# A change to a kernel

A Trainium2 kernel in raw Bass. Each change is traced through the code before it is run; then its result is given, and at the end why.

## The inputs

From the reference program:

~~~python
D_MODEL = 2048
BATCH = 1
SEQ = 256
DEPTH = 2
HEAD_DIM = 128
N_ATTN_HEADS = D_MODEL // (2 * HEAD_DIM)
N_CONV_GROUPS = D_MODEL // (2 * HEAD_DIM)
D_ATTN = N_ATTN_HEADS * HEAD_DIM
D_CONV = N_CONV_GROUPS * HEAD_DIM
D_MIX = D_ATTN + D_CONV
D_IN = 3 * D_ATTN + 3 * D_CONV
SPLIT_POINTS = (D_ATTN, 2 * D_ATTN, 3 * D_ATTN, 3 * D_ATTN + D_CONV, 3 * D_ATTN + 2 * D_CONV)
D_FF = 4 * D_MODEL
CONV_WIDTH = 3
DILATED_CONFIGS = ((128, 1), (512, 4), (2048, 16))
BAND_BLOCK = 128
ROPE_THETA = 10000.0
DEEPNORM_ALPHA = (2 * DEPTH) ** 0.25
DEEPNORM_BETA = (8 * DEPTH) ** -0.25
MOD_SCALE = 0.1
LN_EPS = 1e-5
RMS_EPS = 1e-6
NEG_INF = -1e30
kernel_name = "hymba_dilated_attn_shortconv_deepnorm_adaln"
_drawn_inputs = setup_inputs
def setup_inputs(seed: int = 0) -> dict:
    key = jax.random.key(seed)
    ks = jax.random.split(key, 16)
    f32 = jnp.float32
    col_scale = jnp.ones((D_IN,), f32).at[2 * D_ATTN:3 * D_ATTN].set(DEEPNORM_BETA)
    return {
        "x": jax.random.normal(ks[0], (BATCH, SEQ, D_MODEL), f32),
        "c": jax.random.normal(ks[1], (BATCH, D_MODEL), f32),
        "w_in": jax.random.normal(ks[2], (DEPTH, D_MODEL, D_IN), f32) * (D_MODEL ** -0.5) * col_scale,
        "conv_w": jax.random.normal(ks[3], (DEPTH, CONV_WIDTH, D_CONV), f32) * (CONV_WIDTH ** -0.5),
        "mix_norm_g": 1.0 + 0.02 * jax.random.normal(ks[4], (DEPTH, D_MIX), f32),
        "w_out": jax.random.normal(ks[5], (DEPTH, D_MIX, D_MODEL), f32) * (D_MIX ** -0.5) * DEEPNORM_BETA,
        "w_mod": jax.random.normal(ks[6], (DEPTH, D_MODEL, 6 * D_MODEL), f32) * (D_MODEL ** -0.5) * MOD_SCALE,
        "b_mod": 0.01 * jax.random.normal(ks[7], (DEPTH, 6 * D_MODEL), f32),
        "ln1_g": 1.0 + 0.02 * jax.random.normal(ks[8], (DEPTH, D_MODEL), f32),
        "ln1_b": 0.01 * jax.random.normal(ks[9], (DEPTH, D_MODEL), f32),
        "w_ff1": jax.random.normal(ks[10], (DEPTH, D_MODEL, D_FF), f32) * (D_MODEL ** -0.5) * DEEPNORM_BETA,
        "w_ff2": jax.random.normal(ks[11], (DEPTH, D_FF, D_MODEL), f32) * (D_FF ** -0.5) * DEEPNORM_BETA,
        "ln2_g": 1.0 + 0.02 * jax.random.normal(ks[12], (DEPTH, D_MODEL), f32),
        "ln2_b": 0.01 * jax.random.normal(ks[13], (DEPTH, D_MODEL), f32),
    }
def setup_inputs(seed=0):
    import zlib
    import numpy as np
    out = dict(_drawn_inputs(seed))
    spreads = {}
    factors = {'mix_norm_g': 5.493, 'ln1_b': 3.199, 'ln2_b': 3.284}
    for name, (base, spread) in spreads.items():
        noise = np.random.default_rng([zlib.crc32(name.encode()), seed]).standard_normal(out[name].shape)
        drawn = base * np.exp(spread * noise) if base else spread * noise
        out[name] = __import__('jax').numpy.asarray(drawn.astype(out[name].dtype))
    for name, factor in factors.items():
        out[name] = (out[name] * factor).astype(out[name].dtype)
    return out
~~~

## The kernel

This version passes the check below. Parts that the changes do not touch are left out, as marked.

~~~python
from contextlib import ExitStack
import numpy as np
import concourse.bass as bass
from concourse import mybir
F32 = mybir.dt.float32
F32R = mybir.dt.float32r
ALU = mybir.AluOpType
ACT = mybir.ActivationFunctionType
AX_X = mybir.AxisListType.X
P = 128
D = 2048
SEQ = 256
T = SEQ // P
DEPTH = 2
HEADS = 8
FF = 4 * D
# ... lines 17 to 19 left out
KC = D // P
GK = 2
GROUPS = KC // GK
NCOL = 512
GW = GK * NCOL
AHEAD = 4
RAW = 4
MODS = 4
U_IN = (6 * D // 2) // NCOL
U_OUT = D // NCOL
U_MIX = U_IN + U_OUT
BLOCKS = FF // D
U_LAYER = U_MIX + 2 * BLOCKS * (D // NCOL)
SLAB = 1024
# ... lines 34 to 46 stand in the diff
HEAD_AT = [[[27 + 2 * h for h in range(4)], [44 + 2 * h for h in range(4)]],
           [[20 + 2 * h for h in range(4)], [44 + 2 * h for h in range(4)]]]
O_AT = [[43, 59], [35, 59]]
Z_AT = [66, 90]
# ... lines 51 to 64 stand in the diff
def start_order(p):
    q, i = divmod(p, START_LABELS)
    return i // GK, GK * q + i % GK
def transpose_jobs():
    at, n = {}, 0
    def add(name, count):
        nonlocal n
        at[name] = n
        n += count
    for layer in range(DEPTH):
        modded = layer < DEPTH - 1
        if layer == 0:
            for q in range(START_SLABS):
                add(("start turn", 2 * q), 1)
                add(("start", q), 1)
# ... lines 80 to 106 stand in the diff
    JOB = transpose_jobs()
    ctx = ExitStack()
    with ctx:
        def sb(name, shape, dt=F32):
            return ctx.enter_context(nc.sbuf_tensor(name, shape, dt))
        def sem(name):
            return ctx.enter_context(nc.semaphore(name))
# ... lines 114 to 116 left out
        u_hi = sb("u_hi", [P, KC, SEQ], F32R)
        u_lo = sb("u_lo", [P, KC, SEQ], F32R)
        m_hi = sb("m_hi", [P, KC, SEQ], F32R)
        m_lo = sb("m_lo", [P, KC, SEQ], F32R)
        xt = sb("xt", [P, T, D])
        gate = sb("gate", [P, D])
        mod_raw = sb("mod_raw", [P, MODS, SLAB])
        mod_acc = sb("mod_acc", [P, 2, SLAB])
        utmp = sb("utmp", [P, 2, 2 * SEQ])
        Z = sb("Z", [P, 8200])
        start_raw = Z[:, 0:8 * SLAB].rearrange("p (s n) -> p s n", n=SLAB)
        hid = Z[:, 1024:2048].rearrange("p (t n) -> p t n", t=T)
        lngb = Z[:, 4096:8192].rearrange("p (s a n) -> p s a n", s=4, a=2)
        acc = Z[:, 4096:8192].rearrange("p (t n) -> p t n", t=T)
        S = Z[:, 0:768].rearrange("p (s n) -> p s n", s=2)
        PT = Z[:, 768:1536].rearrange("p (s n) -> p s n", s=2)
        rtmp = Z[:, 1536:2048]
        A = Z[:, 2048:3072].rearrange("p (t n) -> p t n", t=T)
        B = Z[:, 3072:4096].rearrange("p (t n) -> p t n", t=T)
# ... lines 136 to 141 left out
        idn = sb("idn", [P, P])
# ... lines 143 to 149 left out
        mod_col = sb("mod_col", [P, SLABS * SC])
        mod_b = sb("mod_b", [P, SLABS * SC])
# ... lines 152 to 171 left out
        banks = [ctx.enter_context(nc.psum_tensor(f"bank{i}", [P, NCOL], F32)) for i in range(8)]
        pacc = [banks[0:2], banks[2:4]]
        tb = banks[4:6]
        sbank, obank = banks[6], banks[7]
        small_in = sem("small_in")
        x_in = [sem(f"x_in{q}") for q in range(START_SLABS)]
        raw_in = [sem(f"raw_in{j}") for j in range(RAW)]
# ... lines 179 to 184 stand in the diff
        pair_used = sem("pair_used")
# ... lines 186 to 189 left out
        acc_read = [sem(f"acc_read{i}") for i in range(2)]
        t_done = sem("t_done")
        t_read = [sem(f"t_read{i}") for i in range(2)]
# ... lines 193 to 212 left out
        hid_ready = sem("hid_ready")
# ... lines 214 to 217 left out
        block = ctx.enter_context(nc.Block())
# ... lines 219 to 226 stand in the diff
        def _(sp):
            small = [(idn[:], ident), (cs[:], cos), (sn[:], sin), (msk[:], mask), (mod_b[:], b_mod),
                     (mixg[:], mix_g), (cw[:], conv_w), (cc_in[:], cond_c), (lnc[:], ln_cols)]
            for dst, src in small:
                sp.dma_start(dst, src).then_inc(small_in, 16)
# ... lines 232 to 285 left out
        def _(act):
            step = [0]
            def sync(ins):
                ins.then_inc(act_step, 1)
                step[0] += 1
                act.wait_ge(act_step, step[0])
# ... lines 292 to 296 left out
            def ahead(unit, j):
                prepare(unit + (j + AHEAD) // GROUPS, (j + AHEAD) % GROUPS)
            def split(n, slot, job, bank, dst, chunk, affine=None):
                wait_job(act, job)
                if affine is None:
                    act.wait_ge(split_ready, n - 1)
                    nc.scalar.activation(utmp[:, slot, :], tb[bank][:], ACT.Copy).then_inc(t_read[bank], 1)
                else:
                    if not (isinstance(n, int) and n < 2):
                        act.wait_ge(split_ready, n - 1)
                    for c in range(2):
                        scale, bias = affine(chunk + c)
                        ins = nc.scalar.activation(utmp[:, slot, c * SEQ:(c + 1) * SEQ],
                                                   tb[bank][:, c * SEQ:(c + 1) * SEQ], ACT.Identity,
                                                   bias=bias, scale=scale)
                    ins.then_inc(t_read[bank], 1)
            def split_high(read, slot, bank, dst, chunk):
                act.wait_ge(t_read[bank], read)
                nc.scalar.activation(dst[:, chunk:chunk + 2, :], utmp[:, slot, :], ACT.Copy).then_inc(split_hi, 1)
# ... lines 316 to 328 left out
            def load_gate_bias(row):
                act.dma_start(gate[:], b_rows[row:row + 1, :].to_broadcast([P, D])).then_inc(gate_in, 16)
            def normalise(fill, s):
                if s == 0:
                    act.wait_ge(norm_ready, fill)
                sl = xt[:, 0, s * NCOL:(s + 1) * NCOL]
                nc.scalar.activation(sl, sl, ACT.Identity, bias=nmu[:, 0:1], scale=rst[:, 0:1]).then_inc(xhat_ready, 1)
            def deviation(n):
                act.wait_ge(var_ready, n + 1)
                nc.scalar.activation(sd[:], ve[:], ACT.Sqrt).then_inc(sd_ready, 1)
# ... lines 339 to 346 stand in the diff
                normalise(fill, 2)
                fill_job(fill, 2)
                fill_job(fill, 3)
                for j in range(GROUPS):
# ... lines 351 to 356 left out
                    side(j)
            def start_fill(q):
# ... lines 359 to 371 stand in the diff
                def side(u, j):
# ... lines 373 to 459 left out
                for u in range(U_MIX):
                    if u == 0 and layer:
                        fill_unit(2 * layer, base, lambda j: side(0, j))
                    else:
                        for j in range(GROUPS):
                            ahead(base + u, j)
                            side(u, j)
# ... lines 467 to 519 stand in the diff
            nc.scalar.activation(nsn[:], sn[:], ACT.Copy, scale=-1.0).then_inc(cond_exp, 1)
            for j in range(AHEAD):
# ... lines 522 to 531 left out
        def _(dve):
            step = [0]
            def sync(ins):
                ins.then_inc(dve_step, 1)
                step[0] += 1
                dve.wait_ge(dve_step, step[0])
# ... lines 538 to 541 left out
            def ahead(unit, j):
                prepare(unit + (j + AHEAD) // GROUPS, (j + AHEAD) % GROUPS)
            def mod_step(n, k, par, src, arrived, count):
                dve.wait_ge(arrived, count[1])
                a = mod_acc[:, par, :]
                if k == 0:
                    ins = nc.vector.tensor_scalar(a, src, cond[:, 0:1], None, ALU.mult)
                else:
                    dve.wait_ge(mod_used, count[0])
# ... lines 551 to 572 stand in the diff
                    job = job0 + i
                    wait_job(dve, job)
                    sl = slice(half * SLAB + i * NCOL, half * SLAB + (i + 1) * NCOL)
                    nc.vector.scalar_tensor_tensor(out=gate[:, sl], in0=tb[job % 2][:], scalar=1.0, in1=gate[:, sl],
                                                   op0=ALU.add, op1=ALU.add).then_inc(t_read[job % 2], 1)
            def split_low(n, src, hi, lo, chunk):
                dve.wait_ge(split_hi, n + 1)
                nc.vector.tensor_tensor(lo[:, chunk:chunk + 2, :], src, hi[:, chunk:chunk + 2, :].bitcast(F32),
                                        ALU.subtract).then_inc(split_ready, 1)
            def utmp_pair(slot):
                return utmp[:, slot, :].rearrange("p (c n) -> p c n", c=2)
# ... lines 584 to 586 left out
            def root(n, width):
# ... lines 588 to 591 left out
                sync(nc.vector.scalar_tensor_tensor(out=nt[:, w], in0=nt[:, w], scalar=-0.5, in1=ve[:, w],
# ... lines 593 to 606 stand in the diff
                nc.vector.scalar_tensor_tensor(out=nmu[:], in0=mv[:, :, 0], scalar=-1.0, in1=rst[:, 0:T],
                                               op0=ALU.mult, op1=ALU.mult).then_inc(norm_ready, 1)
# ... lines 609 to 620 left out
            def gain(fill, s):
# ... lines 622 to 626 left out
                sl = slice(s * NCOL, (s + 1) * NCOL)
                for t in range(T):
                    ins = nc.vector.tensor_tensor(xt[:, t, sl], xt[:, t, sl], lngb[:, s, 0, :], ALU.mult)
                sync(ins)
# ... lines 631 to 638 stand in the diff
                for i in range(4):
                    fill_low(fill, i)
                for j in range(GROUPS):
                    ahead(unit, j)
# ... lines 643 to 651 stand in the diff
            def start_mods(n, k0, count):
                for k in range(k0, k0 + count):
                    q = n * KC + k
# ... lines 655 to 661 stand in the diff
                nc.vector.tensor_scalar(u_scale[:, sl], mod_col[:, q * SC + 4:(q + 1) * SC], 1.0, None,
                                        ALU.add).then_inc(start_ready, 1)
# ... lines 664 to 676 left out
            def residual(unit, par, s, alpha):
                dve.wait_ge(pair_used, 8 * unit + 8)
                sl = slice(s * NCOL, (s + 1) * NCOL)
                for t in range(T):
                    pr = pacc[par][t]
                    ins = nc.vector.tensor_tensor(pr[:], pr[:], gate[:, sl], ALU.mult)
                sync(ins)
                for t in range(T):
                    ins = nc.vector.scalar_tensor_tensor(out=xt[:, t, sl], in0=xt[:, t, sl], scalar=alpha,
                                                         in1=pacc[par][t][:], op0=ALU.mult, op1=ALU.add)
                ins.then_inc(acc_read[par], 1)
                dve.wait_ge(acc_read[par], unit // 2 + 1)
                for t in range(T):
                    ins = nc.vector.bn_stats(stats[:, t, s, :], xt[:, t, sl])
                sync(ins)
            def mixer(layer):
# ... lines 693 to 707 stand in the diff
# ... lines 708 to 753 left out
                        if p == R_AT[g]:
                            for i in range(2):
# ... lines 756 to 763 left out
                                ins.then_inc(t_read[job % 2], 1)
                            for i in range(2):
                                n = SPLITS * layer + 12 + 2 * g + i
# ... lines 767 to 773 stand in the diff
                def rotate(p, u):
                    dve.wait_ge(pair_used, 8 * base + p + 1)
# ... lines 776 to 824 left out
                for u in range(U_MIX):
                    if u == 0 and layer:
                        fill_unit(2 * layer, base, lambda j: side(0, j))
                    else:
                        for j in range(GROUPS):
# ... lines 830 to 835 left out
                            ahead(base + u, j)
# ... lines 837 to 897 stand in the diff
                if s == 0:
                    u = U_LAYER * layer + U_MIX + 8 * (BLOCKS - 1)
                    dve.wait_ge(acc_read[(u - 1) % 2], (u - 1) // 2 + 1)
                for t in range(T):
                    ins = nc.vector.tensor_tensor(acc[:, t, sl], acc[:, t, sl], gate[:, sl], ALU.mult)
                sync(ins)
# ... lines 904 to 910 stand in the diff
# ... lines 911 to 926 left out
            dve.wait_ge(norm_ready, 2 * DEPTH)
            for s in range(4):
                normalise(s)
# ... lines 930 to 943 stand in the diff
# ... lines 944 to 946 left out
                    for t in range(T):
                        o = acc_pair[t][:]
                        tok = slice(t * P, (t + 1) * P)
                        nc.tensor.matmul(o, hi[:, k, tok], wh, start=(k == 0), stop=False)
# ... lines 951 to 991 stand in the diff
                ins.then_inc(t_done, 1)
            def start_fill(q):
                pe.wait_ge(x_in[q], 16)
                for i in range(2):
# ... lines 996 to 1002 stand in the diff
                    unit, j = start_order(p)
# ... lines 1004 to 1016 left out
            def fill_unit(fill, unit, side):
                fill_slice(fill, 0)
                fill_slice(fill, 1)
# ... lines 1020 to 1041 stand in the diff
                            pe.wait_ge(rope_ready, 4 * layer + 2 * g + which + 1)
                            for i in range(2):
                                src = B if (layer, g, which) == (0, 0, 1) else A
# ... lines 1045 to 1111 left out
                        if p == R_AT[g]:
                            pe.wait_ge(rms_ready, 2 * layer + g + 1)
                            for i in range(2):
# ... lines 1115 to 1121 left out
                                ins.then_inc(t_done, 1)
                if layer == 0:
                    start_units(side)
                for u in range(START_UNITS if layer == 0 else 0, U_MIX):
# ... lines 1126 to 1177 stand in the diff
                mixer(layer)
# ... lines 1179 to 1195 left out
def kernel(x, c, w_in, conv_w, mix_norm_g, w_out, w_mod, b_mod, ln1_g, ln1_b, w_ff1, w_ff2, ln2_g, ln2_b):
# ... lines 1197 to 1202 left out
    w_mod, b_mod = np.array(w_mod), np.array(b_mod)
    cols = np.arange(2 * D).reshape(2, START_SLABS, NCOL).transpose(1, 0, 2).reshape(-1)
# ... lines 1205 to 1210 left out
    arrays = {
# ... lines 1212 to 1216 left out
        "w_ff1": _groups(np.asarray(w_ff1)),
# ... lines 1218 to 1224 stand in the diff
        "ln2_g": np.asarray(ln2_g), "ln2_b": np.asarray(ln2_b),
# ... lines 1226 to 1237 left out
~~~

## The check

Each version is built for the chip and then run in the instruction-level simulator with its race detector on. The run must end, and the outputs must be finite and agree with the reference within bounds. A version can fail by a data race, a semaphore race, a deadlock, NaN or inf, wrong values, a read of memory that it has not written, or a refusal by the build. The simulator fills memory that was never written with NaN and refuses most reads of bytes that still belong to an earlier tile.

## Change 1, to the kernel above

~~~diff
--- before.py
+++ after.py
@@ -34,13 +34,27 @@
 SC = SLAB // P
 SLABS = DEPTH * 6 * D // SLAB
 START_SLABS = 2 * D // SLAB
-MIX_SLABS = 6
-MIX_MOD_AT = [([17] * 4 + [p for p in range(18, 8 * 16) if p % 8 != 7])[:MIX_SLABS * KC],
-              [8 * u + j for u in range(1, 16) for j in range(7) if j != 3 or u >= 9][:MIX_SLABS * KC]]
-FF_MOD_AT = (1, 3, 4, 6)
+MIX_SLABS = (6, 4)
+FF_SLABS = (8, 2)
+MIXER_AT = [8 * U_LAYER * layer for layer in range(DEPTH)]
+FF_AT = [8 * (U_LAYER * layer + U_MIX) for layer in range(DEPTH)]
+FF_UNITS = 8 * BLOCKS
+def mod_positions():
+    mixer0 = ([17] * 4 + [p for p in range(18, 8 * U_MIX) if p % 8 != 7])[:MIX_SLABS[0] * KC]
+    ff0 = sorted([8 * w + j for w in range(1, FF_UNITS - 1) for j in (1, 3, 4, 6)]
+                 + [8 * w + 7 for w in (1, 2, 3, 9, 10, 11, 17, 18)])
+    mixer1 = sorted([8 * u + j for u in range(1, 15) for j in (0, 2, 4, 6)]
+                    + [8 * u + 1 for u in (1, 2, 3, 9, 10, 11, 12, 13)])
+    ff1 = sorted([8 * w + 4 for w in range(1, 25)] + [8 * w + 1 for w in range(1, 9)])
+    out = []
+    for base, count, local in ((MIXER_AT[0], MIX_SLABS[0], mixer0), (FF_AT[0], FF_SLABS[0], ff0),
+                               (MIXER_AT[1], MIX_SLABS[1], mixer1), (FF_AT[1], FF_SLABS[1], ff1)):
+        assert len(local) == count * KC
+        out += [base + p for p in local]
+    return out
+MOD_AT = mod_positions()
 SPLITS = 56
-LOOP_H = (0, 2, 4, 6)
-MOD_LAYER = MIX_SLABS + 8
+HID_J = 2
 QK_END = [[(19, 21), (31, 39)], [(7, 15), (31, 39)]]
 Q_AT = [[22, 34], [10, 34]]
 K_AT = [[25, 42], [18, 42]]
@@ -51,14 +65,25 @@
 B_AT = [72, 96]
 SSQ_AT = [74, 98]
 R_AT = [76, 100]
-def taken(layer):
-    return set(Q_AT[layer] + K_AT[layer] + O_AT[layer] + Z_AT + B_AT + R_AT
-               + [start + 3 for g in range(2) for start in HEAD_AT[layer][g]])
-RED_AT = [[min(p for p in range(MIX_MOD_AT[layer][KC * (i + 1) - 1] + 2, 8 * U_MIX) if p not in taken(layer))
-           for i in range(MIX_SLABS - 1)] for layer in range(DEPTH)]
-def gate_half(layer, i):
-    first = 0 if layer == 0 else 4
-    return i - first if i - first in (0, 1) else None
+TAKEN = set()
+for _layer in range(DEPTH):
+    TAKEN |= {MIXER_AT[_layer] + _p
+              for _p in (Q_AT[_layer] + K_AT[_layer] + O_AT[_layer] + Z_AT + B_AT + R_AT
+                         + [_start + 3 for _g in range(2) for _start in HEAD_AT[_layer][_g]])}
+    TAKEN |= {FF_AT[_layer] + 8 * _w + HID_J for _w in range(FF_UNITS) if 1 <= _w % 8 <= 4}
+GATE_SLABS = {12 * layer + 6 * part + 4 + half: (2 * layer + part, half)
+              for layer in range(DEPTH) for part in range(2) for half in range(2)}
+RED_NOT_BEFORE = {16: FF_AT[0] + 8 * 29, 17: FF_AT[0] + 8 * 31}
+def red_positions():
+    out = {}
+    for i in range(SLABS - START_SLABS):
+        n = START_SLABS + i
+        p = max(MOD_AT[KC * (i + 1) - 1] + 2, RED_NOT_BEFORE.get(n, 0))
+        while p in TAKEN or p in out:
+            p += 1
+        out[p] = n
+    return out
+RED_AT = red_positions()
 START_UNITS = 3
 START_LABELS = GK * START_UNITS
 START_LAST = START_LABELS * START_SLABS - START_LABELS - 1
@@ -80,27 +105,23 @@
                 add(("start turn", 2 * q + 1), 1)
         else:
             add(("fill", 2 * layer), 8)
-            add(("rows", 2 * layer), 4)
         side = []
         for g in range(2):
             side += [(Q_AT[layer][g], g, 0, "q", 2, g), (K_AT[layer][g], g, 1, "k", 2, g)]
             side += [(HEAD_AT[layer][g][h] + 3, g, 2, "p", 1, 4 * g + h) for h in range(4)]
             side += [(O_AT[layer][g], g, 3, "o", 2, g), (Z_AT[g], g, 4, "z", 2, g), (B_AT[g], g, 5, "b", 2, g),
                      (R_AT[g], g, 6, "r", 2, g)]
-        side += [(p, -1, 0, "red", 2 if layer == 0 and i < 2 else 1, i) for i, p in enumerate(RED_AT[layer])
-                 if not (layer and gate_half(layer, i) is not None)]
+        first, last = MIXER_AT[layer], FF_AT[layer]
+        side += [(p - first, -1, 0, "red", 2 if n in GATE_SLABS else 1, n) for p, n in RED_AT.items()
+                 if first <= p < last]
         for _, _, _, name, count, i in sorted(side):
-            add((name, layer, i), count)
-        if modded:
-            add(("red", layer, 5), 1)
+            add((name, i) if name == "red" else (name, layer, i), count)
         add(("fill", 2 * layer + 1), 8)
-        if not modded:
-            add(("rows", 2 * layer + 1), 4)
-        add(("loop", layer), 3 * (8 + 2 * modded))
-        add(("last h0", layer), 2)
-        if modded:
-            add(("last gate", layer), 4)
-        add(("last h1", layer), 6)
+        side = [(8 * (8 * block + s + 1) + HID_J, "hid", 2, (block, s)) for block in range(BLOCKS) for s in range(4)]
+        side += [(p - last, "red", 2 if n in GATE_SLABS else 1, n) for p, n in RED_AT.items()
+                 if last <= p < last + 8 * FF_UNITS]
+        for _, name, count, i in sorted(side):
+            add((name, i) if name == "red" else (name, layer) + i, count)
     return at
 def build(nc, x, cond_c, ln_cols, w_in, w_out, w_ff1, w_ff2, w_mod, b_mod, b_rows, conv_w, mix_g, ln1_g, ln1_b,
           ln2_g, ln2_b, cos, sin, mask, ident, out):
@@ -179,6 +200,7 @@
         start_in = [sem(f"start_in{j}") for j in range(8)]
         mod_in = [sem(f"mod_in{j}") for j in range(MODS)]
         gate_in = sem("gate_in")
+        folded = sem("folded")
         gb_in = [sem(f"gb_in{j}") for j in range(4)]
         hi_ready = sem("hi_ready")
         lo_ready = sem("lo_ready")
@@ -219,8 +241,6 @@
         start_acc = [pacc[1], [sbank, obank], pacc[0]]
         def norm_index(fill):
             return 6 * ((fill - 1) // 2) + (4 if fill % 2 else 5)
-        def at(b, per, const):
-            return const if b is None else b * per + const
         def wait_job(eng, n):
             eng.wait_ge(t_done, n + 1)
         @block.sync
@@ -339,8 +359,8 @@
             def fill_unit(fill, unit, side):
                 deviation(norm_index(fill))
                 normalise(fill, 0)
-                if fill >= 2:
-                    load_gate_bias(fill - 1)
+                if fill % 2:
+                    load_gate_bias(fill)
                 normalise(fill, 1)
                 fill_job(fill, 0)
                 fill_job(fill, 1)
@@ -359,13 +379,13 @@
                 act.wait_ge(start_ready, q + 1)
                 fill_job(0, 2 * q)
                 fill_job(0, 2 * q + 1)
-            def relu_square(b, u0):
+            def relu_square(u0):
                 par = u0 % 2
-                act.wait_ge(pair_used, at(b, 64, 8 * u0 + 8))
+                act.wait_ge(pair_used, 8 * u0 + 8)
                 for t in range(T):
                     ins = nc.scalar.activation(hid[:, t, :], pacc[par][t][:], ACT.Relu)
                 ins.then_inc(acc_read[par], 1)
-                act.wait_ge(acc_read[par], at(b, 4, u0 // 2 + 1))
+                act.wait_ge(acc_read[par], u0 // 2 + 1)
                 nc.scalar.activation(hid[:], hid[:], ACT.Square).then_inc(hid_ready, 1)
             def mixer(layer):
                 base = U_LAYER * layer
@@ -467,53 +487,38 @@
                             q, i = divmod(8 * u + j, START_LABELS)
                             if layer == 0 and q + 1 < START_SLABS and i == START_LABELS - 2:
                                 start_fill(q + 1)
-            def gate_rows(job0):
-                for i in range(4):
-                    job = job0 + i
-                    wait_job(act, job)
-                    nc.scalar.activation(gate[:, i * NCOL:(i + 1) * NCOL], tb[job % 2][:],
-                                         ACT.Identity, bias=1.0).then_inc(t_read[job % 2], 1)
-            def hidden(layer, b, s, block_no, job0):
-                per = 8 + 2 * (layer < DEPTH - 1)
+            def turned(layer, block_no, s):
                 for i in range(2):
-                    n = at(b, 8, SPLITS * layer + 24 + 8 * block_no + 2 * s + i)
-                    bank = (job0 + i) % 2
-                    split(n, i, at(b, per, job0 + i), bank, m_hi, 4 * s + 2 * i)
-                    split_high(at(b, per // 2, (job0 + i) // 2 + 1), i, bank, m_hi, 4 * s + 2 * i)
+                    job = JOB[("hid", layer, block_no, s)] + i
+                    n = SPLITS * layer + 24 + 8 * block_no + 2 * s + i
+                    split(n, i, job, job % 2, m_hi, 4 * s + 2 * i)
+                    split_high(job // 2 + 1, i, job % 2, m_hi, 4 * s + 2 * i)
             def mlp(layer):
                 base = U_LAYER * layer + U_MIX
                 def after_up(j):
                     if j == 7:
-                        relu_square(None, base)
+                        relu_square(base)
                         act.wait_ge(x_ready, 4 * (2 * layer + 1))
                         for t in range(T):
                             nc.scalar.activation(acc[:, t, :], zero[:].to_broadcast([P, D]),
                                                  ACT.Copy).then_inc(acc_zero, 1)
                 fill_unit(2 * layer + 1, base, after_up)
-                with act.Fori(0, BLOCKS - 1) as b:
-                    for v in range(8):
-                        for j in range(GROUPS):
-                            ahead(b * 8 + (base + 1 + v), j)
-                            if v < 4 and j == 2:
-                                hidden(layer, b, v, 0, JOB[("loop", layer)] + LOOP_H[v])
-                        if v in (0, 1, 2, 7):
-                            relu_square(b, base + 1 + v)
-                last = base + 8 * (BLOCKS - 1) + 1
                 final = layer == DEPTH - 1
-                for v in range(7):
+                for w in range(1, FF_UNITS):
+                    block_no, s = divmod(w, 8)
                     for j in range(GROUPS):
-                        if not (final and v == 6 and j + AHEAD >= GROUPS):
-                            ahead(last + v, j)
-                        if v < 4 and j == 2:
-                            job0 = JOB[("last h0", layer)] if v == 0 else JOB[("last h1", layer)] + 2 * (v - 1)
-                            hidden(layer, None, v, BLOCKS - 1, job0)
-                        if not final and v == 0 and j == 5:
-                            gate_rows(JOB[("last gate", layer)])
-                        if v == 4 and j == 0:
+                        if not (final and w == FF_UNITS - 1 and j + AHEAD >= GROUPS):
+                            ahead(base + w, j)
+                        if 1 <= s <= 4 and j == HID_J:
+                            turned(layer, block_no, s - 1)
+                        if w == FF_UNITS - 3 and j == 0:
                             act.wait_ge(split_ready, SPLITS * (layer + 1))
                             load_gb(2 * layer + 2)
-                    if v < 3:
-                        relu_square(None, last + v)
+                        if not final and w == FF_UNITS - 4 and j == 4:
+                            act.wait_ge(folded, layer + 1)
+                            load_gate_bias(2 * layer + 2)
+                    if s < 4:
+                        relu_square(base + w)
             act.wait_ge(small_in, 16 * 9)
             act.wait_ge(ones_ready, 3)
             nc.scalar.activation(cc_e[:], cc_in[:], ACT.Exp, scale=-1.0).then_inc(cond_exp, 1)
@@ -551,22 +556,25 @@
                     ins = nc.vector.scalar_tensor_tensor(out=a, in0=src, scalar=cond[:, k:k + 1], in1=a,
                                                          op0=ALU.mult, op1=ALU.add)
                 ins.then_inc(mod_used, 1)
-            def mod_next(q, loop=None):
-                k, par = q % KC, q // KC % 2
+            def mod_next(q):
                 first = START_SLABS * KC
-                if loop is None:
-                    count = (first + q, 16 * (q // MODS + 1))
-                else:
-                    count = (loop * 32 + (first + q), loop * (16 * 32 // MODS) + 16 * (q // MODS + 1))
-                mod_step(None, k, par, mod_raw[:, q % MODS, :], mod_in[q % MODS], count)
-            def reduced(n, job, bank, loop_n=None):
+                mod_step(None, q % KC, q // KC % 2, mod_raw[:, q % MODS, :], mod_in[q % MODS],
+                         (first + q, 16 * (q // MODS + 1)))
+            def mods(p):
+                for q, at in enumerate(MOD_AT):
+                    if at == p:
+                        mod_next(q)
+            def slab_done(p):
+                n = RED_AT.get(p)
+                if n in GATE_SLABS:
+                    gate_sum(GATE_SLABS[n][1], JOB[("red", n)], GATE_SLABS[n][0] + 1)
+                elif n is not None:
+                    reduced(n, JOB[("red", n)])
+            def reduced(n, job):
                 wait_job(dve, job)
-                if loop_n is None:
-                    cols = slice(n * SC, (n + 1) * SC)
-                    o, b = mod_col[:, cols], mod_b[:, cols]
-                else:
-                    o, b = mod_col[:, bass.ds(loop_n, SC)], mod_b[:, bass.ds(loop_n, SC)]
-                nc.vector.tensor_tensor(o, tb[bank][:, 0:SC], b, ALU.add).then_inc(t_read[bank], 1)
+                cols = slice(n * SC, (n + 1) * SC)
+                nc.vector.tensor_tensor(mod_col[:, cols], tb[job % 2][:, 0:SC], mod_b[:, cols],
+                                        ALU.add).then_inc(t_read[job % 2], 1)
             def gate_sum(half, job0, row):
                 dve.wait_ge(gate_in, 16 * row)
                 for i in range(2):
@@ -593,14 +601,11 @@
                                                     op0=ALU.mult, op1=ALU.mult))
                 return nc.vector.scalar_tensor_tensor(out=rst[:, w], in0=nt[:, w], scalar=1.5, in1=rst[:, w],
                                                       op0=ALU.add, op1=ALU.mult)
-            def statistics(fill, slab=None):
+            def statistics(fill):
                 for t in range(T):
                     ins = nc.vector.bn_aggr(mv[:, t, :], stats[:, t, :, :])
                 sync(ins)
                 nc.vector.tensor_scalar(ve[:, 0:T], mv[:, :, 1], LN_EPS, None, ALU.add).then_inc(var_ready, 1)
-                if slab is not None:
-                    reduced(slab[0], slab[1], slab[1] % 2)
-                    dve.wait_ge(t_read[slab[1] % 2], slab[1] // 2 + 1)
                 if fill < 2 * DEPTH:
                     modulation(fill)
                 sync(root(norm_index(fill), T))
@@ -631,8 +636,8 @@
                 for t in range(T):
                     ins = nc.vector.tensor_tensor(xt[:, t, sl], xt[:, t, sl], lngb[:, s, 1, :], ALU.add)
                 ins.then_inc(x_ready, 1)
-            def fill_unit(fill, unit, side, slab=None):
-                statistics(fill, slab)
+            def fill_unit(fill, unit, side):
+                statistics(fill)
                 dve.wait_ge(norm_ready, fill)
                 for s in range(4):
                     normalise(s)
@@ -643,9 +648,6 @@
                     if j in (1, 4):
                         fill_low(fill, 4 if j == 1 else 6)
                         fill_low(fill, 5 if j == 1 else 7)
-                    if fill >= 2 and j == 5:
-                        gate_sum(0, JOB[("rows", fill)], fill)
-                        gate_sum(1, JOB[("rows", fill)] + 2, fill)
                     if j in (2, 3, 5, 6):
                         gain(fill, (2, 3, 5, 6).index(j))
                     side(j)
@@ -655,7 +657,7 @@
                     mod_step(n, k, n % 2, start_raw[:, q % 8, :], start_in[q % 8], (q, 16 * (q // 8 + 1)))
             def start_scale(q):
                 job = JOB[("start", q)]
-                reduced(q, job, job % 2)
+                reduced(q, job)
                 dve.wait_ge(t_read[job % 2], job // 2 + 1)
                 sh, sl = slice(q * SC, q * SC + 4), slice(4 * q, 4 * q + 4)
                 nc.vector.tensor_copy(u_shift[:, sl], mod_col[:, sh])
@@ -693,15 +695,9 @@
                 base = U_LAYER * layer
                 def side(u, j):
                     p = 8 * u + j
-                    if p in MIX_MOD_AT[layer] and not (layer == 0 and p == START_LAST):
-                        mod_next(MIX_MOD_AT[layer].index(p) + layer * MOD_LAYER * KC)
-                    for i, at in enumerate(RED_AT[layer]):
-                        if p == at and gate_half(layer, i) is None:
-                            n = START_SLABS + layer * MOD_LAYER + i
-                            job = JOB[("red", layer, i)]
-                            reduced(n, job, job % 2)
-                        elif p == at and layer == 0:
-                            gate_sum(i, JOB[("red", layer, i)], 1)
+                    if not (layer == 0 and p == START_LAST):
+                        mods(MIXER_AT[layer] + p)
+                    slab_done(MIXER_AT[layer] + p)
                     for g in range(2):
                         for which in range(2):
                             if p == QK_END[layer][g][which]:
@@ -767,7 +763,7 @@
                                 split_low(n, Y[:, 2 * i:2 * i + 2, :], m_hi, m_lo, 8 + 4 * g + 2 * i)
                     if p == 8 * U_IN:
                         for i in range(2):
-                            job = JOB[("rows", 2)] + 2 + i if layer else JOB[("red", 0, 1)] + i
+                            job = JOB[("red", 12 * layer + 5)] + i
                             dve.wait_ge(t_read[job % 2], job // 2 + 1)
                     if j == 7 and u >= U_IN:
                         residual(base + u, u % 2, u - U_IN, ALPHA)
@@ -837,61 +833,37 @@
                             side(u, j)
             def mlp(layer):
                 base = U_LAYER * layer + U_MIX
-                modded = layer < DEPTH - 1
-                stride = 8 + 2 * modded
-                q0 = (layer * MOD_LAYER + MIX_SLABS) * KC
-                slab0 = START_SLABS + layer * MOD_LAYER + MIX_SLABS
-                fill_unit(2 * layer + 1, base, lambda j: None,
-                          (START_SLABS + layer * MOD_LAYER + 5, JOB[("red", layer, 5)]) if modded else None)
-                loop0 = JOB[("loop", layer)]
-                with dve.Fori(0, BLOCKS - 1) as b:
-                    q = 0
-                    for v in range(8):
-                        unit = b * 8 + (base + 1 + v)
-                        for j in range(GROUPS):
-                            ahead(unit, j)
-                            if modded and j in FF_MOD_AT:
-                                mod_next(q0 + q, loop=b)
-                                q += 1
-                            if v < 4 and j == 2:
-                                for i in range(2):
-                                    n = b * 8 + (SPLITS * layer + 24 + 2 * v + i)
-                                    split_low(n, utmp_pair(i), m_hi, m_lo, 4 * v + 2 * i)
-                            if modded and (v, j) in ((4, 1), (7, 7)):
-                                off = 8 + (v == 7)
-                                reduced(None, b * stride + (loop0 + off), (loop0 + off) % 2,
-                                        loop_n=b * (2 * SC) + (slab0 + (v == 7)) * SC)
-                        if 3 <= v < 7:
-                            par = (v + 1) % 2
-                            s = v - 3
-                            sl = slice(s * NCOL, (s + 1) * NCOL)
-                            dve.wait_ge(pair_used, 8 * unit + 8)
-                            if v == 3:
+                final = layer == DEPTH - 1
+                fill_unit(2 * layer + 1, base, lambda j: None)
+                for w in range(1, FF_UNITS):
+                    block_no, s = divmod(w, 8)
+                    for j in range(GROUPS):
+                        if not (final and w == FF_UNITS - 1 and j + AHEAD >= GROUPS):
+                            ahead(base + w, j)
+                        mods(8 * (base + w) + j)
+                        if 1 <= s <= 4 and j == HID_J:
+                            for i in range(2):
+                                n = SPLITS * layer + 24 + 8 * block_no + 2 * (s - 1) + i
+                                split_low(n, utmp_pair(i), m_hi, m_lo, 4 * (s - 1) + 2 * i)
+                        slab_done(8 * (base + w) + j)
+                        if w in (FF_UNITS - 6, FF_UNITS - 5) and j == 5:
+                            s0 = 2 * (w - (FF_UNITS - 6))
+                            fold(layer, s0)
+                            fold(layer, s0 + 1)
+                    if s >= 4:
+                        par = (base + w) % 2
+                        if block_no == BLOCKS - 1:
+                            residual(base + w, par, s - 4, 1.0)
+                        else:
+                            sl = slice((s - 4) * NCOL, (s - 3) * NCOL)
+                            dve.wait_ge(pair_used, 8 * (base + w) + 8)
+                            if s == 4:
                                 dve.wait_ge(acc_zero, T * (layer + 1))
                             for t in range(T):
                                 ins = nc.vector.tensor_tensor(acc[:, t, sl], pacc[par][t][:], acc[:, t, sl], ALU.add)
                             ins.then_inc(acc_read[par], 1)
-                last = base + 8 * (BLOCKS - 1) + 1
-                final = layer == DEPTH - 1
-                q = q0 + 32 * (BLOCKS - 1)
-                for v in range(7):
-                    for j in range(GROUPS):
-                        if not (final and v == 6 and j + AHEAD >= GROUPS):
-                            ahead(last + v, j)
-                        if modded and (j in FF_MOD_AT or (v < 4 and j == 7)):
-                            mod_next(q)
-                            q += 1
-                        if v < 4 and j == 2:
-                            for i in range(2):
-                                n = 8 * (BLOCKS - 1) + SPLITS * layer + 24 + 2 * v + i
-                                split_low(n, utmp_pair(i), m_hi, m_lo, 4 * v + 2 * i)
-                        if v in (1, 2) and j == 5:
-                            fold(layer, 2 * (v - 1))
-                            fold(layer, 2 * (v - 1) + 1)
-                    if v >= 3:
-                        residual(last + v, (v + 1) % 2, v - 3, 1.0)
             def fold(layer, s):
-                job = (JOB[("rows", 2 * layer + 1)] if layer else JOB[("last gate", layer)]) + s
+                job = JOB[("red", 12 * layer + 10 + s // 2)] + s % 2
                 dve.wait_ge(t_read[job % 2], job // 2 + 1)
                 sl = slice(s * NCOL, (s + 1) * NCOL)
                 par = s % 2
@@ -904,7 +876,11 @@
                 for t in range(T):
                     ins = nc.vector.scalar_tensor_tensor(out=xt[:, t, sl], in0=xt[:, t, sl], scalar=ALPHA,
                                                          in1=acc[:, t, sl], op0=ALU.mult, op1=ALU.add)
-                sync(ins)
+                if s == 3:
+                    ins.then_inc(folded, 1)
+                    dve.wait_ge(folded, layer + 1)
+                else:
+                    sync(ins)
             nc.vector.memset(ones[:], 1.0).then_inc(ones_ready, 1)
             nc.vector.memset(ve[:], 1.0).then_inc(ones_ready, 1)
             nc.vector.memset(zero[:], 0.0).then_inc(ones_ready, 1)
@@ -930,14 +906,10 @@
                 gain(2 * DEPTH, s)
         @block.tensor
         def _(pe):
-            def begin_job(job, bank=None, reads=None):
-                bank = job % 2 if bank is None else bank
-                if reads is None:
-                    reads = job // 2
-                    if reads < 1:
-                        return tb[bank]
-                pe.wait_ge(t_read[bank], reads)
-                return tb[bank]
+            def begin_job(job):
+                if job >= 2:
+                    pe.wait_ge(t_read[job % 2], job // 2)
+                return tb[job % 2]
             def group(label, slot, k0, acc_pair, hi, lo):
                 pe.wait_ge(lo_ready, label + 1)
                 for kk in range(GK):
@@ -951,41 +923,37 @@
                         nc.tensor.matmul(o, lo[:, k, tok], wh, start=False, stop=False)
                         ins = nc.tensor.matmul(o, hi[:, k, tok], wl, start=False, stop=(k == KC - 1))
                 ins.then_inc(pair_used, 1)
-            def unit_groups(b, u0, hi, lo, operand=None, side=None):
-                par = u0 % 2
-                unit = at(b, 8, u0)
+            def unit_groups(unit, hi, lo, operand=None, side=None):
+                par = unit % 2
                 for j in range(GROUPS):
-                    if j == 0 and u0 >= 2:
-                        pe.wait_ge(acc_read[par], at(b, 4, u0 // 2))
+                    if j == 0 and unit >= 2:
+                        pe.wait_ge(acc_read[par], unit // 2)
                     if operand is not None:
                         pe.wait_ge(split_ready, operand + (j + 1))
                     group(8 * unit + j, j % AHEAD, GK * j, pacc[par], hi, lo)
                     if side is not None:
                         side(j)
-            def reduce_slab(par, job, bank=None, reads=None, steps=None):
-                b = begin_job(job, bank, reads)
+            def reduce_slab(par, job, steps):
+                b = begin_job(job)
                 pe.wait_ge(mod_used, steps)
                 for c in range(SC):
                     ins = nc.tensor.matmul(b[:, c:c + 1], mod_acc[:, par, c * P:(c + 1) * P], ones[:, 0:1],
                                            start=True, stop=True)
                 ins.then_inc(t_done, 1)
-            def gate_rows(part, job0, after):
-                pe.wait_ge(t_read[after % 2], after // 2 + 1)
-                for i in range(4):
-                    b = begin_job(job0 + i)
-                    for c in range(4):
-                        col = part * KC + 4 * i + c
-                        ins = nc.tensor.matmul(b[:, c * P:(c + 1) * P], mod_col[:, col:col + 1].to_broadcast([P, P]),
-                                               idn[:], start=True, stop=True)
-                    ins.then_inc(t_done, 1)
             def gate_slab(par, job0, steps):
                 for i in range(2):
                     b = begin_job(job0 + i)
                     pe.wait_ge(mod_used, steps)
                     nc.tensor.matmul(b[:], ones[:, 0:1].to_broadcast([P, P]), mod_acc[:, par, i * NCOL:(i + 1) * NCOL],
                                      start=True, stop=True).then_inc(t_done, 1)
-            def turn(job, src, bank=None, reads=None):
-                b = begin_job(job, bank, reads)
+            def slab_sum(p):
+                n = RED_AT.get(p)
+                if n in GATE_SLABS:
+                    gate_slab(n % 2, JOB[("red", n)], (n + 1) * KC)
+                elif n is not None:
+                    reduce_slab(n % 2, JOB[("red", n)], (n + 1) * KC)
+            def turn(job, src):
+                b = begin_job(job)
                 for c in range(2):
                     for t in range(T):
                         ins = nc.tensor.transpose(b[:, c * SEQ + t * P:c * SEQ + (t + 1) * P], src(c, t), idn[:])
@@ -996,7 +964,7 @@
                     c0 = 4 * q + 2 * i
                     turn(JOB[("start turn", 2 * q + i)], lambda c, t: xt[:, t, (c0 + c) * P:(c0 + c + 1) * P])
                     if i == 0:
-                        reduce_slab(q % 2, JOB[("start", q)], steps=KC * (q + 1))
+                        reduce_slab(q % 2, JOB[("start", q)], KC * (q + 1))
             def start_units(side):
                 start_fill(0)
                 for p in range(START_SLABS * START_LABELS):
@@ -1020,22 +988,13 @@
                 def both(j):
                     if j in (1, 3):
                         fill_slice(fill, 2 if j == 1 else 3)
-                    if fill >= 2 and j == 5:
-                        steps = (START_SLABS + MOD_LAYER + (MIX_SLABS if fill == 3 else 0)) * KC
-                        gate_slab(0, JOB[("rows", fill)], steps)
-                        gate_slab(1, JOB[("rows", fill)] + 2, steps)
                     side(j)
-                unit_groups(None, unit, u_hi, u_lo, operand=fill // 2 * SPLITS + fill % 2 * 16, side=both)
+                unit_groups(unit, u_hi, u_lo, operand=fill // 2 * SPLITS + fill % 2 * 16, side=both)
             def mixer(layer):
                 base = U_LAYER * layer
                 def side(u, j):
                     p = 8 * u + j
-                    for i, at in enumerate(RED_AT[layer]):
-                        done = (START_SLABS + layer * MOD_LAYER + i + 1) * KC
-                        if p == at and gate_half(layer, i) is None:
-                            reduce_slab(i % 2, JOB[("red", layer, i)], steps=done)
-                        elif p == at and layer == 0:
-                            gate_slab(i % 2, JOB[("red", layer, i)], done)
+                    slab_sum(MIXER_AT[layer] + p)
                     for g in range(2):
                         if p in (Q_AT[layer][g], K_AT[layer][g]):
                             name, which = ("q", 0) if p == Q_AT[layer][g] else ("k", 1)
@@ -1126,52 +1085,27 @@
                     if u == 0:
                         fill_unit(2 * layer, base, lambda j: side(0, j))
                     elif u < U_IN:
-                        unit_groups(None, base + u, u_hi, u_lo, side=lambda j: side(u, j))
+                        unit_groups(base + u, u_hi, u_lo, side=lambda j: side(u, j))
                     else:
-                        unit_groups(None, base + u, m_hi, m_lo, side=lambda j: side(u, j),
+                        unit_groups(base + u, m_hi, m_lo, side=lambda j: side(u, j),
                                     operand=SPLITS * layer + 8 if u == U_IN else None)
-                if layer < DEPTH - 1:
-                    reduce_slab(1, JOB[("red", layer, 5)],
-                                steps=(START_SLABS + layer * MOD_LAYER + 6) * KC)
             def mlp(layer):
                 base = U_LAYER * layer + U_MIX
-                modded = layer < DEPTH - 1
-                stride = 8 + 2 * modded
-                steps0 = (START_SLABS + layer * MOD_LAYER + MIX_SLABS) * KC
-                split0 = SPLITS * layer + 24
-                def turn_hidden(unit_index, job, bank=None, reads=None):
-                    pe.wait_ge(hid_ready, unit_index)
-                    for i in range(2):
-                        turn(job + i, lambda c, t: hid[:, t, (2 * i + c) * P:(2 * i + c + 1) * P],
-                             None if bank is None else (bank + i) % 2,
-                             None if reads is None else reads(i))
+                def side(w, j):
+                    block_no, s = divmod(w, 8)
+                    if 1 <= s <= 4 and j == HID_J:
+                        pe.wait_ge(hid_ready, 16 * layer + 4 * block_no + s)
+                        for i in range(2):
+                            turn(JOB[("hid", layer, block_no, s - 1)] + i,
+                                 lambda c, t: hid[:, t, (2 * i + c) * P:(2 * i + c + 1) * P])
+                    slab_sum(8 * (base + w) + j)
                 fill_unit(2 * layer + 1, base, lambda j: None)
-                loop0 = JOB[("loop", layer)]
-                with pe.Fori(0, BLOCKS - 1) as b:
-                    for v in range(8):
-                        def side(j, v=v):
-                            if v < 4 and j == 2:
-                                turn_hidden(b * 4 + (16 * layer + v + 1), b * stride + (loop0 + 2 * v),
-                                            bank=(loop0 + 2 * v) % 2,
-                                            reads=lambda i: b * (stride // 2) + (loop0 + 2 * v + i) // 2)
-                            if modded and (v, j) in ((4, 1), (7, 7)):
-                                off = 8 + (v == 7)
-                                reduce_slab(int(v == 7), b * stride + (loop0 + off), bank=(loop0 + off) % 2,
-                                            reads=b * (stride // 2) + (loop0 + off) // 2,
-                                            steps=b * 32 + (steps0 + KC * (1 + (v == 7))))
-                        up = v in (0, 1, 2, 7)
-                        unit_groups(b, base + 1 + v, u_hi if up else m_hi, u_lo if up else m_lo,
-                                    operand=b * 8 + split0 if v == 3 else None, side=side)
-                last = base + 8 * (BLOCKS - 1) + 1
-                for v in range(7):
-                    def side(j, v=v):
-                        if v < 4 and j == 2:
-                            turn_hidden(16 * layer + 4 * (BLOCKS - 1) + v + 1,
-                                        JOB[("last h0", layer)] if v == 0 else JOB[("last h1", layer)] + 2 * (v - 1))
-                        if modded and v == 0 and j == 5:
-                            gate_rows(6 * layer + 5, JOB[("last gate", layer)], loop0 + 9)
-                    unit_groups(None, last + v, u_hi if v < 3 else m_hi, u_lo if v < 3 else m_lo,
-                                operand=split0 + 8 * (BLOCKS - 1) if v == 3 else None, side=side)
+                for w in range(1, FF_UNITS):
+                    block_no, s = divmod(w, 8)
+                    up = s < 4
+                    unit_groups(base + w, u_hi if up else m_hi, u_lo if up else m_lo,
+                                operand=SPLITS * layer + 24 + 8 * block_no if s == 4 else None,
+                                side=lambda j: side(w, j))
             pe.wait_ge(ones_ready, 3)
             pe.wait_ge(small_in, 16 * 9)
             for layer in range(DEPTH):
@@ -1218,7 +1152,7 @@
         "w_ff2": _groups(np.asarray(w_ff2)),
         "w_mod": wm.reshape(-1, P, SLAB),
         "b_mod": b_mod.reshape(SLABS * SC, P).T,
-        "b_rows": b_mod.reshape(DEPTH, 2, 3, D)[:, :, 2].reshape(DEPTH * 2, D)[[0, 2, 3]],
+        "b_rows": b_mod.reshape(DEPTH, 2, 3, D)[:, :, 2].reshape(DEPTH * 2, D),
         "conv_w": np.asarray(conv_w).reshape(DEPTH * 3 * 8, P).T,
         "mix_g": np.asarray(mix_norm_g).reshape(DEPTH * KC, P).T,
         "ln1_g": np.asarray(ln1_g), "ln1_b": np.asarray(ln1_b),
~~~

### Trace

1. The diff, hunk by hunk.
 - Constants: `MIX_SLABS` becomes `(6, 4)`, `FF_SLABS = (8, 2)`; `MOD_AT`, `TAKEN`, `GATE_SLABS`, `RED_AT` hold absolute positions.
 - `transpose_jobs`: the "rows", "loop", "last" jobs go; "red" is keyed by slab, "hid" by block and slice.
 - New semaphore `folded`; `at` removed.
 - ScalarE: `load_gate_bias(fill)` on odd fills, plus one late in `mlp`; the hardware loop is unrolled; `gate_rows` goes.
 - VectorE: `mods`, `slab_done`; `statistics` loses its slab; `fold` uses "red" jobs.
 - TensorE: `slab_sum`; simpler `begin_job`, `unit_groups`, `turn`.
 - Host: `b_rows` keeps all four rows.

2. Sizes. U_IN = 6144/512 = 12, U_OUT = 4, U_MIX = 16, BLOCKS = 4, U_LAYER = 16 + 32 = 48. SLABS = 24, START_SLABS = 4, leaving 20 = 6+8+4+2. `MIXER_AT` = 0, 384; `FF_AT` = 128, 512; FF_UNITS = 32.

3. Do the asserts hold? mixer0: positions 18..127 without residue 7. 110 positions, of which 23, 31, ..., 127 are 14, so 96, plus 4 is 100, cut to 96. ff0: w 1..30, 30×4 = 120, plus 8 = 128 = 8×16. mixer1: 14×4 + 8 = 64 = 4×16. ff1: 24 + 8 = 32 = 2×16. All close.

4. `mods(p)` runs `mod_next(q)` for every matching q, so position 17 gives four. `START_LAST` = 6·4−6−1 = 17, skipped in `side`; it was skipped before, so an unseen line handles it. The old text used `MIX_MOD_AT` for the mixer only; the omitted caller at START_LAST probably calls `mod_next(q)`, and the old signature's `loop=None` default makes a one-argument call valid. That line is left out.

5. Slab kinds. Per layer 12 slabs; `GATE_SLABS` keys: 4, 5, 10, 11, 16, 17, 22, 23, with rows 0, 0, 1, 1, 2, 2, 3, 3. Slab parity `n % 2` against VectorE's `q // KC % 2` with q = (n−4)·16 + k: (n−4)%2 = n%2. It agrees. Steps `(n+1)*KC` equals start 64 plus (n−3)·16. It agrees.

6. RED positions. Slab n uses i = n−4, and MOD_AT[16(i+1)−1]+2. mixer0 list: four 17s, then 18,19,20,21,22,24,25,26,27,28,29,30 gives 16: last 30, red at 32 (taken holds Q 22,34; K 25,42; O 43,59; heads 30,32,34,36; so 32 is taken, 33 is free): slab 4 at 33. Next 16: 32,33,...: last at 32,33,34,35,36,37,38,40..46,48,49 → 49; +2 = 51. Heads group 1 start 44, so 47,49,51,53 are taken: 51→52. Slab 5 at 52. Next: 50..54 (5), 56..62 (7), 64..67 (4): 67, red 69, slab 6. Next 68,69,70 (3), 72..78 (7), 80..85 (6): 85, red 87, slab 7. Next 86, 88..94 (7), 96..102 (7), 104: red 106, slab 8. Next 105..110 (6), 112..118 (7), 120..122 (3): red 124, slab 9. All lie below 128.

7. Does the accumulator get overwritten before its reduction? Slab n+2 starts in the same parity; its k==0 write in `mod_step` must wait for the reduction's matmul. Slab 6 starts at 50, before slab 5's red at 52 but after slab 4's at 33. VectorE at 33 ran `reduced`/`gate_sum`, which waits `t_done`, so order is closed. Generally red n comes before slab n+2 starts unless `RED_NOT_BEFORE` delays it: slabs 16 and 17 are forced to 128+232 = 360 and 376. Which slabs occupy ff0? i = 6..13, n = 10..17. So 16 and 17 are ff0's last two. Slab 18 (parity 0) starts in mixer1, first position 384+8 = 392, after 360. Slab 19 starts later than 376. Closed.

8. ff0 positions. Per w four, with eight extra. Slabs in order: w1..3 have 5 each (15), w4 first 1 → 16: slab 10 ends at local 33, red 35, absolute 163. TAKEN residue 2 with w%8 in 1..4: 34 taken, 35 free. Slab 11: w4 three, w5, w6, w7 four each =15, w8 one: ends 65, red 67. Slab 12: w8 three, w9 5, w10 5 =13, w11 three (1,3,4): ends 92, red 94. Slab 13: w11 6,7 (2), w12, w13, w14 (12)=14, w15 two (1,3): ends 123, red 125. Slab 14: w15 two, w16 4, w17 5, w18 5: 16: ends 151, red 153. Slab 15: w19..22: ends 182, red 184. Slab 16: w23..26: ends 214, red 232. Slab 17: w27..30: ends 246, max(248, 248) = local 248. Slab 16's reds are n=16 at absolute 360, n=17 at 376.

9. Parity for slab 14/16 etc. Slab 12 starts at local 67 (w8, j=3), with slab 10 reduced at 35. Slab 13 starts 94; slab 11 reduced 67. Slab 14 starts 126; 12 reduced 94. Slab 15 starts w19; 13 reduced 125. All closed. Within one position VectorE runs `mods` before `slab_done`, and TensorE needs only the slab's own steps. Slab 12's first step at 67 has `mods(67)` before slab 11's red; parity 0 is free.

10. `mod_used` wait equality: `reduce_slab` waits ≥(n+1)·16; VectorE's steps beyond only enter the other parity. Good.

11. What are slabs 16 and 17? Layer 1, part 0 gate: row 2, `gate_sum(half, job, 3)`: it waits `gate_in >= 48`. Loads: an initial one (row 0) lies in omitted text; then fill 1: row 1; then w=28 j=4 of layer 0: row 2; fill 3: row 3. Counts 1, 2, 3, 4. Rows+1 match. The initial row-0 load is outside the diff: previously rows [0,2,3] had fill 2→row 1, fill 3→row 2, so waits of 32 and 48 imply one initial load of row 0. It agrees.

12. Gate buffer hazards. Row 1's load at fill 1 runs after `normalise(fill, 0)`, which waits `norm_ready`, which VectorE raises after all residuals of the mixer (unit 12..15) read `gate`. Old layer 1 did the same. Slabs 10/11 `gate_sum` at 163, 195 then write it. `fold` reads at w=26, 27 j=5. Row 2's load: `act.wait_ge(folded, layer+1)`; `folded` increments at s==3 after the last fold, and earlier folds were `sync`ed. But in s==3 does the gate read, the `acc*gate` multiply, come before `sync(ins)`? Yes. Closed.

13. Slab 16 at 360 = w 29, j 0: TensorE's `gate_slab`, VectorE waits gate_in 48. ScalarE issues the load at w=28, j=4, after `folded`, which comes at w=27, j=5 of VectorE. No cycle: ScalarE's `ahead` prepares up to four groups on, and VectorE's w=27 needs only earlier prepares. `folded` comes from VectorE w=27, j=5; VectorE needs ScalarE's earlier splits, done. The TensorE groups needed there are already prepared.

14. Then fill 2's `residual` reads gate at layer 1 units U_IN. The wait at `p == 8 * U_IN` uses JOB[("red", 12*layer+5)], slab 17, both halves. For t_read both banks: i=0 and 1 cover the second slab; bank counters are cumulative on VectorE and ScalarE in job order. Residuals with 1.0 on units 28–31 in layer 0 do they read `gate`? `residual` multiplies `pr` by `gate[:, sl]` whatever alpha is. In layer 0's last block, `residual(base + w, par, s - 4, 1.0)` runs at s = 4..7, w = 28..31, so it reads `gate` for all four slices.

15. Is that overwritten by row 2? The load starts at w=28 j=4, after `folded` at w=27. The residuals at w=28..31 end each unit, j=7 done, and multiply the last block's down-projection by `gate`. That product needs row 1 of layer 0 (part 1 gate). The load writes the row-2 bias over `gate` [P, 2048] with only `folded` as its guard. At w=28's end, VectorE reads `gate[:, 0:512]`, with nothing between it and the load.16. The values too. VectorE at w=29, j=0 runs `gate_sum(0, ..., 3)`, which waits `gate_in` 48 and adds 1 plus slab 16 into columns 0:1024. At the end of w=29, `residual(..., s=1)` reads columns 512:1024, now holding layer 1's part 0 gate. w=30 reads columns 1024:1536, which hold the bare bias row. So at least three of four slices of the last block are scaled by the wrong gate.

17. Was that ordering there before? The old layer 0 loaded the next bias in `fill_unit` at fill 2, after `normalise(fill, 0)`, which waits `norm_ready` behind all residuals. The new `folded` covers only the `acc` product, not the four later reads. Does any other wait separate them? ScalarE at w=28 waits only on `prepare`, `turned` and `folded`; the `split_ready` wait and `load_gb` sit at w=29. None waits on `acc_read` of unit base+28.

18. Is the s=0 read ordered with the DMA? Nothing that VectorE waits for on its way to the w=28 residual proves the load complete; it waits `gate_in` 48 only at w=29. The DMA waits only `folded`. So the DMA write of `gate[:]` and the read of `gate[:, 0:512]` have no edge either way: a race on every schedule.

19. Remaining places. Hid jobs: `hid_ready` 16·layer + 4·block + s gives 1 at w=1 (relu at w=0), 4 at w=4, 16 at w=28. Closed. `turned`'s reads `job // 2 + 1` need each slice's first job on either bank; per-bank counts are in job order, and all names add 1 or 2 with `job % 2`. Single "red" jobs shift parity, but `job // 2` still counts per bank. Closed.

20. ff1: slab 22 has w1..8 two each, ending local 68 (w=8, j=4), red at 70; slab 23 w9..24, ending 196, red 198. `fold` at w=26 follows. Row 3 was loaded at fill 3. Closed. mixer1 red positions fall at or before local 127; they precede `modulation` for fill 3.

21. Weighing. The fault is the row-2 bias load in layer 0 at w=28, guarded by `folded` alone, while `residual` reads `gate` through w=31. The race is met first at the w=28 residual; wrong values would follow it. The forecast is a data race on `gate`.

Verdict before the run: it fails with a data race (chance of passing: 4 in 100).

### Result

The version failed with a data race.

~~~text
RaceCondition: Single-core race (core 0)
READ(gate) without proper synchronization with prior op WRITE(gate) that updates gate_in to 48, but this READ only waited on gate_in >= 32. The prior op is SDMA packets on HWDGE queue of Activation (qActDynamicHW) engines 0,1,2,3,4,5,6,7,8,9,10,11,12,13,14,15 (#10 on engine 0).
Prior Instruction I-3158 : ACT DMACopy wait:S[folded]>=1 out=[dt.float32@gate_set:[[2048, 128], [1, 2048]]] in=[dt.float32@b_rows_dram_set+4096:[[0, 128], [1, 2048]]] queue=qActDynamicHW mode=Copy oob_is_err=True cce_op=AluOpType.bypass single_packet=False ant_dge_precooked=True  update:S[gate_in]+=16
Current Instruction I-7080 : DVE TensorTensor wait:S[pair_used]>=360 out=[dt.float32@bank0_set:[[512, 128], [1, 512]]] in=[dt.float32@bank0_set:[[512, 128], [1, 512]], dt.float32@gate_set:[[2048, 128], [1, 512]]] op=AluOpType.mult 
~~~

## Trying a fix

Steps 14 to 18 found it. The `gate_in` 48 write is layer 0's row-2 load, guarded by `folded`; `pair_used` 360 marks unit 44, the w=28 `residual`. The load and both `gate_sum` calls for slabs 16 and 17 must follow the residuals, behind `norm_ready` of fill 2.

~~~diff
--- before.py
+++ after.py
@@ -74,5 +74,5 @@
 GATE_SLABS = {12 * layer + 6 * part + 4 + half: (2 * layer + part, half)
               for layer in range(DEPTH) for part in range(2) for half in range(2)}
-RED_NOT_BEFORE = {16: FF_AT[0] + 8 * 29, 17: FF_AT[0] + 8 * 31}
+RED_NOT_BEFORE = {16: MIXER_AT[1] + 5, 17: MIXER_AT[1] + 6}
 def red_positions():
     out = {}
@@ -360,6 +360,5 @@
                 deviation(norm_index(fill))
                 normalise(fill, 0)
-                if fill % 2:
-                    load_gate_bias(fill)
+                load_gate_bias(fill)
                 normalise(fill, 1)
                 fill_job(fill, 0)
@@ -515,7 +514,4 @@
                             act.wait_ge(split_ready, SPLITS * (layer + 1))
                             load_gb(2 * layer + 2)
-                        if not final and w == FF_UNITS - 4 and j == 4:
-                            act.wait_ge(folded, layer + 1)
-                            load_gate_bias(2 * layer + 2)
                     if s < 4:
                         relu_square(base + w)
~~~

The row-2 load now follows `normalise(2, 0)`, whose `norm_ready` wait lies behind all four residuals. Slabs 16 and 17 reduce at 389 and 390, after fill 2's eight jobs and before slab 18 reuses `mod_acc` at 392. Load counts stay 32, 48, 64, and `JOB` follows `RED_AT`. `folded` remains only a VectorE step. The main risk is another fault later in layer 1 or a left-out use of the old positions. Chance of passing: 85 in 100.

The patched version passed the check.

The run confirms the cure: row 2's load and the sums of slabs 16 and 17 now follow every layer 0 residual, and no later fault showed. It was not run on a chip, and no hunk was tested alone. The patch gives up loading and summing this gate during the MLP's last units; the rest of the change stays. `folded` now orders VectorE only with itself, so `sync(ins)` could replace it in `fold`.

## Why change 1 failed

Deciding rule, from the code: a buffer may be refilled only after its last reader. Before the change, the wait for `norm_ready` in `normalise(fill, 0)` kept this load behind all the residuals. A chip would be harmed: the Trainium skill's architecture overview has the engines synchronize only through semaphores, and none orders the w=28 `residual`'s read of `gate` against the load.

The trace in hindsight. The forecast was right, by the right cause: steps 14, 15 and 18 found it.

Step 1, "hold absolute positions": `GATE_SLABS` holds (row, half) by slab. Step 9, "Slab 14 starts 126": slab 13 ends at 123 and the next position is 124, still after slab 12's reduction at 94. Step 12, "Closed" after row 2's load: `folded` closes it only against the folds, and steps 14 and 15 reopen it. Step 19, "all names add 1 or 2": "fill" adds 8.

Step 4 (the step at `START_LAST`) and step 11 (row 0's first load) rested on left-out lines; the message's counts agree with step 11. Step 16's wrong values were not run; the patched version has neither the early load nor the early sums.

To carry over. When a change moves a refill of a shared buffer, list every reader of the old contents, helpers such as `residual` included, and check that what the refill waits for puts it after all of them.
